# A change to a kernel

A Trainium2 kernel in raw Bass. Each change is traced through the code before it is run; then its result is given, and at the end why.

## The inputs

From the reference program:

~~~python
D_MODEL = 1024
BATCH = 1
SEQ = 1024
DEPTH = 2
DEC_BATCH = 8
DEC_SEQ = 1
PAST_LEN = 2048
PAGE_SIZE = 128
N_META = 16
QBLK = 128
N_BUCKETS = 32
MAX_DIST = 128
EPS = 1e-6
A_HEADS = 8
A_KV = 2
A_GROUP = A_HEADS // A_KV
A_DH = 64
A_DV = 2 * A_DH
A_WIDTH = A_HEADS * A_DV
B_HEADS = 4
B_DK = 128
B_DV = 128
B_WIDTH = B_HEADS * B_DV
B_QKV = 2 * B_HEADS * B_DK + B_WIDTH
CONV_W = 4
GDN_CHUNK = 64
C_HEADS = 8
C_KV = 2
C_GROUP = C_HEADS // C_KV
C_DH = 128
C_WIDTH = C_HEADS * C_DH
IDX_HEADS = 8
IDX_DIM = 64
TOPK_MAX = 256
N_BIAS_HEADS = A_HEADS
N_EVEN = (DEPTH + 1) // 2
N_ODD = DEPTH // 2
EVEN_COLS = (A_HEADS * 2 * A_DH, A_KV * 2 * A_DH, A_KV * A_DV, A_WIDTH, B_QKV, B_WIDTH, B_HEADS, B_HEADS)
ODD_COLS = (C_HEADS * C_DH, C_KV * C_DH, C_KV * C_DH, C_WIDTH, IDX_HEADS * IDX_DIM, IDX_DIM, IDX_HEADS)
kernel_name = 'hybrid_diffattn_gdn_dsa_step'
~~~

The reference program's inputs, by name, type and shape:

~~~text
x_prompt: float32 [1, 1024, 1024]
x_sample: float32 [8, 1, 1024]
cache_a_k: float32 [1, 160, 128, 2, 2, 64]
cache_a_v: float32 [1, 160, 128, 2, 128]
state_b_s: float32 [1, 8, 4, 128, 128]
state_b_conv: float32 [1, 8, 3, 1536]
cache_c_k: float32 [1, 160, 128, 2, 128]
cache_c_v: float32 [1, 160, 128, 2, 128]
cache_c_idx: float32 [1, 160, 128, 64]
page_table: int32 [8, 16]
meta: float32 [16, 1024]
bias_table: float32 [32, 8]
final_norm: float32 [1024]
norm_e: float32 [1, 1024]
w_in_e: float32 [1, 1024, 4616]
w_out_e: float32 [1, 1536, 1024]
lam_q1: float32 [1, 64]
lam_k1: float32 [1, 64]
lam_q2: float32 [1, 64]
lam_k2: float32 [1, 64]
subln_a: float32 [1, 128]
conv_b: float32 [1, 4, 1536]
a_log_b: float32 [1, 4]
dt_bias_b: float32 [1, 4]
norm_b: float32 [1, 128]
norm_o: float32 [1, 1024]
w_in_o: float32 [1, 1024, 3144]
w_out_o: float32 [1, 1024, 1024]
~~~

## The kernel

This version passes the check below. Parts that the changes do not touch are left out, as marked.

~~~python
from contextlib import ExitStack
import numpy as np
import concourse.bass as bass
import concourse.mybir as mybir
F32 = mybir.dt.float32
I32 = mybir.dt.int32
BF16 = mybir.dt.bfloat16
ALU = mybir.AluOpType
ACT = mybir.ActivationFunctionType
AX = mybir.AxisListType.X
P = 128
D = 1024
KC = D // P
N_META, SEQ, NB = 16, 1024, 8
L = N_META + SEQ
T = L + NB
FULL = L // P
TAIL = L - FULL * P
LAST = T - FULL * P
NT = FULL + 1
EPS = 1e-6
PAGE, N_PAGES = 128, 16
PAST = PAGE * N_PAGES
H, KV, G = 8, 2, 4
LAM_INIT = 0.8 - 0.6
B_H = 4
CONV = 4
TOPK = 256
NEG = -1e30
SAMPLE_ROW = 32
SLICES = [(0, 350), (350, 350), (700, 348)]
FAR = FULL * P + P - 1
BIAS_W = FAR + P
TOK_K, TOK_V, TOK_G, TOK_R = 0, 256, 512, 1536
TOK_W = 1536 + 520
KV_COLS = [(1024, 512, TOK_K, False)]
GATE_COLS = [(1536, 512, TOK_G, True), (2048, 512, TOK_G + 512, True)]
REST_0 = [(4096, 512, TOK_R, True), (4608, 8, TOK_R + 512, False)]
REST_1 = [(3072, 72, TOK_R, False)]
MID = 2560
def row_view(ap):
    return ap.rearrange("(o n) -> o n", o=1)
# ... lines 43 to 47 left out
class Steps:
    def __init__(self, eng, sem, base=0):
        self.eng, self.sem, self.base, self.n = eng, sem, base, 0
    def after(self, ins):
        self.n += 1
        ins.then_inc(self.sem, 1)
        self.eng.wait_ge(self.sem, self.base + self.n)
def alone(eng, m):
    eng.sem_inc(m.s_idle, 1)
def load_rows(nc, m, io, tag, next_load=None):
    rows_in = m.sem(f"{tag}_rows_in")
    with nc.Block() as block:
        @block.sync
        def _(sp):
            xp = io["x_prompt"].rearrange("b s d -> (b s) d")
            xs = io["x_sample"].rearrange("b s d -> (b s) d")
            first = P - N_META
            sp.dma_start(m.h[0:N_META, 0, :], io["meta"]).then_inc(rows_in, 16)
            sp.dma_start(m.h[N_META:P, 0, :], xp[0:first, :]).then_inc(rows_in, 16)
            body = xp[first:first + (FULL - 1) * P, :].rearrange("(t p) d -> p t d", p=P)
            sp.dma_start(m.h[:, 1:FULL, :], body).then_inc(rows_in, 16)
            sp.dma_start(m.h[0:TAIL, FULL, :], xp[SEQ - TAIL:SEQ, :]).then_inc(rows_in, 16)
            sp.dma_start(m.h[TAIL:LAST, FULL, :], xs).then_inc(rows_in, 16)
# ... lines 71 to 92 stand in the diff
        squares = E(nc.sbuf_tensor(f"{tag}_squares", [P, D], F32))
        ss = E(nc.sbuf_tensor(f"{tag}_ss", [P, NT], F32))
        rstd = E(nc.sbuf_tensor(f"{tag}_rstd", [P, NT], F32))
        scaled = E(nc.sbuf_tensor(f"{tag}_scaled", [P, 2, D], F32))
        gain_t = E(nc.sbuf_tensor(f"{tag}_gain", [P, KC], F32))
        gain_in, root, sq_step, scaled_ready, turned, copied, inverse = (
            m.sem(f"{tag}_{x}") for x in ("gain_in", "root", "sq_step", "scaled", "turned", "copied", "inverse"))
        with nc.Block() as block:
            @block.scalar
            def _(act):
                with nc.allow_non_contiguous_dma(reason="a gain vector onto partitions"):
                    act.dma_start(gain_t[:], gain.rearrange("(c p) -> p c", p=P)).then_inc(gain_in, 16)
                own_steps = Steps(act, sq_step)
                for t in range(NT):
                    r = P if t < FULL else LAST
                    own_steps.after(nc.scalar.activation(squares[0:r], m.h[0:r, t, :], ACT.Square,
                                                         accum_out=ss[0:r, t:t + 1]))
                nc.scalar.activation(rstd[:, 0:FULL], ss[:, 0:FULL], ACT.Sqrt, scale=1.0 / D,
                                     bias=m.eps[:, 0:1])
                nc.scalar.activation(rstd[0:LAST, FULL:NT], ss[0:LAST, FULL:NT], ACT.Sqrt, scale=1.0 / D,
                                     bias=m.eps[0:LAST, 0:1]).then_inc(root, 1)
                act.wait_ge(inverse, 1)
                def tile(t, turn, slot, r):
                    act.wait_ge(turned, t + 1)
                    alone(act, m)
                    nc.scalar.activation(scaled[0:r, slot], m.h[0:r, bass.ds(t, 1), :], ACT.Copy,
                                         scale=rstd[0:r, bass.ds(t, 1)]).then_inc(scaled_ready, 1)
                over_tiles(act, tile)
            @block.vector
            def _(dve):
# ... lines 123 to 127 left out
                def tile(t, turn, slot, r):
                    dve.wait_ge(turned, t + 3)
                    src = m.ps[:, 2 * slot:2 * slot + 2, :].rearrange("p a (b c) -> p (a b) c", c=P)[:, :, 0:r]
# ... lines 131 to 135 left out
            def _(pe):
                pe.sem_inc(turned, 2)
                def tile(t, turn, slot, r):
                    pe.wait_ge(scaled_ready, t + 1)
                    pe.wait_ge(copied, t + 1)
                    for c in range(KC):
                        bank, at = 2 * slot + c // 4, (c % 4) * P
                        last = nc.tensor.transpose(m.ps[:, bank, at:at + r], scaled[0:r, slot, c * P:(c + 1) * P],
                                                   m.ident[0:r, 0:r])
                    last.then_inc(turned, 1)
                over_tiles(pe, tile)
# ... lines 147 to 149 left out
        def _(sp):
            for program in sync:
                program(sp)
        @block.tensor
        def _(pe):
            for program in tensor:
                program(pe)
        @block.scalar
        def _(act):
            for program in scalar:
                program(act)
        @block.vector
        def _(dve):
            for program in vector:
                program(dve)
def token_programs(own, nc, m, w, groups, tok, tag, two=True, spare=None):
    starts = [sum(g[1] for g in groups[:j]) for j in range(len(groups))]
    width = sum(g[1] for g in groups)
    by_act = [j for j, g in enumerate(groups) if g[3] or not two]
    by_dve = [j for j in range(len(groups)) if j not in by_act]
    n_act, n_dve = len(by_act), len(by_dve)
# ... lines 171 to 177 left out
    E = own.enter_context
    own_width = width - (groups[-1][1] if spare is not None else 0)
    wt = E(nc.sbuf_tensor(f"{tag}_w", [P, KC, own_width], F32))
    weights = [wt[:, :, a:a + g[1]] if a < own_width else spare for a, g in zip(starts, groups)]
    rows = E(nc.sbuf_tensor(f"{tag}_rows", [P, 2, KC, P], F32))
    stage = E(nc.sbuf_tensor(f"{tag}_stage", [P, 2, width], F32))
    w_in = [m.sem(f"{tag}_w_in{j}") for j in range(len(groups))]
    rows_ready, product, act_out, dve_out = (
        m.sem(f"{tag}_{x}") for x in ("rows", "product", "act_out", "dve_out"))
    stored = [m.sem(f"{tag}_stored{s}") for s in range(2)]
    wr = w.rearrange("(c p) n -> p c n", p=P)
# ... lines 189 to 231 left out
    def vector(dve):
        if n_dve:
            dve.sem_inc(dve_out, n_dve)
            def tile(t, turn, slot, r):
                for j in by_dve:
                    dve.wait_ge(product, len(groups) * t + j + 1)
                    if j == by_dve[0]:
                        dve.wait_ge(stored[slot], per_tile * (turn + 1))
                    nc.vector.tensor_copy(stage[0:r, slot, starts[j]:starts[j] + groups[j][1]],
                                          m.ps[0:r, j, 0:groups[j][1]]).then_inc(dve_out, 1)
            over_tiles(dve, tile)
    def tensor(pe):
        def tile(t, turn, slot, r):
            pe.wait_ge(rows_ready, t + 1)
            for j, g in enumerate(groups):
                pe.wait_ge(w_in[j], 16)
                if j in by_act:
                    pe.wait_ge(act_out, n_act * t + by_act.index(j) + 1)
                else:
                    pe.wait_ge(dve_out, n_dve * t + by_dve.index(j) + 1)
                for c in range(KC):
                    last = nc.tensor.matmul(m.ps[0:r, j, 0:g[1]], rows[:, slot, c, 0:r],
                                            weights[j][:, c, :],
                                            start=(c == 0), stop=(c == KC - 1))
# ... lines 256 to 277 stand in the diff
    def load(sp):
        def turn(n, i, part):
            for s in range(2):
# ... lines 281 to 287 stand in the diff
            for s in range(2):
                pe.wait_ge(w_in[s], 16 * n + 16)
                for j in range(2):
                    for k, (t0, tn) in enumerate(SLICES):
                        pe.wait_ge(first_out if j == 0 else second_out, NS * (2 * n + s) + k + 1)
                        for c in range(KC):
                            last = nc.tensor.matmul(m.ps[:, NS * j + k, 0:tn],
                                                    wring[:, s, c, j * P:(j + 1) * P],
                                                    m.actT[:, c, t0:t0 + tn],
                                                    start=(c == 0), stop=(c == KC - 1))
                        last.then_inc(product, 1)
        over_turns(pe, turn)
    def evacuate(eng, tiles, copy):
        for j in tiles:
            eng.sem_inc(first_out if j == 0 else second_out, NS)
        def turn(n, i, part):
            for s in range(2):
                for j in tiles:
                    for k, (t0, tn) in enumerate(SLICES):
                        eng.wait_ge(product, credit + NS * (2 * (2 * n + s) + j) + k + 1)
                        copy(part[2][:, bass.ds(4 * i + 2 * s + j, 1), t0:t0 + tn],
                             m.ps[:, NS * j + k, 0:tn]).then_inc(first_out if j == 0 else second_out, 1)
        over_turns(eng, turn)
# ... lines 311 to 320 left out
def feature_units(own, nc, m, w, first, dest, tag):
    tiles = dest.shape[1]
    NS = len(SLICES)
    wring = own.enter_context(nc.sbuf_tensor(f"{tag}_w", [P, 2, KC, 2 * P], F32))
    w_in = [m.sem(f"{tag}_w_in{s}") for s in range(2)]
    product, copied = m.sem(f"{tag}_product"), m.sem(f"{tag}_copied")
    wr = w.rearrange("(c p) n -> p c n", p=P)
# ... lines 328 to 343 left out
    def copy(act, u):
        t0, tn = SLICES[u % NS]
        act.wait_ge(product, u + 1)
        nc.scalar.activation(dest[:, u // NS, t0:t0 + tn], m.ps[:, u % (2 * NS), 0:tn], ACT.Copy,
                             scale=64 ** -0.5).then_inc(copied, 1)
    return load, make, copy
def gate_programs(own, nc, m, io):
    NG = NT + NB
    E = own.enter_context
# ... lines 353 to 357 left out
    cleared, raw_in, magnitude, exps, step = (m.sem("dg_" + n) for n in
                                              ("cleared", "raw_in", "magnitude", "exps", "step"))
    def load(sp):
        c0 = TOK_R + 512
# ... lines 362 to 380 left out
        steps = Steps(dve, step)
# ... lines 382 to 386 left out
        steps.after(nc.vector.scalar_tensor_tensor(out=x[:], in0=x[:], scalar=0.0, in1=e[:], op0=ALU.max,
                                                   op1=ALU.add))
        steps.after(nc.vector.scalar_tensor_tensor(out=m.gates[:, :, 0:4], in0=x[:], scalar=-1.0,
                                                   in1=head(rate[:]), op0=ALU.mult, op1=ALU.mult))
# ... lines 391 to 393 left out
def convolve_and_normalise(nc, m, io):
    NF, NQK = 12, 2 * B_H
    NS = len(SLICES)
    with ExitStack() as own:
        E = own.enter_context
# ... lines 399 to 403 left out
        past_in, turned, copied, conv_out, conv_step, sample_out, silued, stored = (
            m.sem("cv_" + x) for x in ("past_in", "turned", "copied", "out", "step", "sample", "silued", "stored"))
        taps = NB * 3
        sq = E(nc.sbuf_tensor("l2_sq", [P, 2, T], F32))
        root = E(nc.sbuf_tensor("l2_root", [P, 2, T], F32))
        epsq = E(nc.sbuf_tensor("l2_epsq", [P, 1], F32))
        squared, summed, rooted, scaled, inverse, eps_set = (
            m.sem("l2_" + x) for x in ("squared", "summed", "rooted", "scaled", "inverse", "eps_set"))
# ... lines 412 to 528 left out
        E = own.enter_context
        sb = lambda name, shape: E(nc.sbuf_tensor("dp_" + name, shape, F32))
# ... lines 531 to 533 left out
        gu, far, decay, low_up = mats("gu", 1), mats("far", 1), mats("decay", 1), mats("low_up", 2)
# ... lines 535 to 554 left out
        ps = lambda g, bank, k0, k1, r, c: m.ps[:, 4 * g + bank, :].rearrange("p (k h c) -> p k h c", k=2, h=HG)[
            0:r, k0:k1, :, 0:c]
        part = lambda t, g, k0, k1, r, c: t[0:r, g, k0:k1, :, 0:c]
# ... lines 558 to 635 left out
                    def copy(g, dst, src, out):
                        nc.scalar.copy(dst, src).then_inc(s[g][out], 1)
# ... lines 638 to 846 left out
def delta_samples(nc, m, io):
    NS_ = NB * B_H
    with ExitStack() as own:
        E = own.enter_context
        sb = lambda name, shape: E(nc.sbuf_tensor("ds_" + name, shape, F32))
# ... lines 852 to 859 left out
        with nc.Block() as block:
            @block.sync
            def _(sp):
                sp.dma_start(S[:], io["state_b_s"][0].rearrange("b h k v -> k (b h) v")).then_inc(s["in_"], 16)
                sp.dma_start(gate[:], m.tok[L:T, TOK_R:TOK_R + 512]).then_inc(s["in_"], 16)
                with nc.allow_non_contiguous_dma(reason="a gain vector onto partitions"):
                    sp.dma_start(norm_g[:], io["norm_b"].rearrange("o p -> p o")).then_inc(s["in_"], 16)
                sp.wait_ge(s["state_out"], NB)
                sp.dma_start(io["sb_s"][0].rearrange("b h k v -> k (b h) v"), S[:]).then_inc(s["stored"], 16)
                sp.wait_ge(s["stored"], 16)
            @block.scalar
            def _(act):
                nc.scalar.activation(eg[:], m.gates[:, NT:NT + NB, 0:4], ACT.Exp).then_inc(s["eg_out"], 1)
                act.wait_ge(s["o_mm"], 1)
                nc.scalar.copy(o[:], m.ps[:, 3, 0:NS_].rearrange("p (b h) -> p b h", h=B_H))
                nc.scalar.activation(osq[:], m.ps[:, 3, 0:NS_], ACT.Square).then_inc(s["osq_out"], 1)
                act.wait_ge(s["sum_mm"], 1)
                nc.scalar.activation(rs[:], m.ps[:, 4, 0:NS_], ACT.Sqrt, scale=1.0 / P, bias=m.eps[:, 0:1])\
                    .then_inc(s["rs_out"], 1)
# ... lines 879 to 902 left out
            def _(dve):
# ... lines 904 to 910 left out
                n0 = steps.n
                wide = lambda ap: ap.rearrange("p b h -> p h b").to_broadcast([P, B_H, P])
                eye = m.ident[:].rearrange("p (o c) -> p o c", o=1).to_broadcast([P, B_H, P])
                with dve.Fori(0, NB) as b:
# ... lines 915 to 920 left out
                    k = m.mixT[:, B_H:2 * B_H, bass.ds(L + b, 1)].to_broadcast([P, B_H, P])
                    steps.after(nc.vector.tensor_tensor(ku[:], m.ps[:, 1, :].rearrange("p (h c) -> p h c", h=B_H), k,
                                                        ALU.mult))
                    nc.vector.tensor_tensor(sample, sample, ku[:], ALU.add).then_inc(s["state_out"], 1)
                steps = Steps(dve, s["own_step"], 2 * NB + n0)
                dve.wait_ge(s["osq_out"], 1)
                steps.after(nc.vector.tensor_scalar(o[:], o[:], norm_g[:, 0:1], None, ALU.mult))
                dve.wait_ge(s["gate_mm"], 1)
                steps.after(nc.vector.tensor_tensor(o[:], o[:], m.ps[:, 5, 0:NS_].rearrange("p (h b) -> p b h", b=NB),
                                                    ALU.mult))
                dve.wait_ge(s["rs_out"], 1)
# ... lines 932 to 987 stand in the diff
        k = E(nc.sbuf_tensor(f"{tag}_k", [P, NT, KV * P], F32))
        kv_in, turned, cleared = (m.sem(f"{tag}_{x}") for x in ("in", "turned", "cleared"))
        with nc.Block() as block:
            @block.sync
            def _(sp):
                sp.wait_ge(cleared, 1)
                for dst, c0 in ((k, TOK_K), (m.v, TOK_V)):
                    src = tok[:, c0:c0 + KV * P]
                    sp.dma_start(dst[:, 0:FULL, :], src[0:FULL * P].rearrange("(t p) c -> p t c", p=P))\
                        .then_inc(kv_in, 16)
                    sp.dma_start(dst[0:LAST, FULL, :], src[FULL * P:T]).then_inc(kv_in, 16)
                sp.wait_ge(kv_in, 64)
            @block.tensor
            def _(pe):
                pe.wait_ge(kv_in, 64)
                for g in range(KV):
                    for t in range(NT):
                        r = P if t < FULL else LAST
                        last = nc.tensor.transpose(m.ps[:, 3 * g + t // 4, t % 4 * P:t % 4 * P + r],
                                                   k[0:r, t, g * P:(g + 1) * P], m.ident[0:r, 0:r])
                last.then_inc(turned, 1)
            @block.vector
            def _(dve):
                dve.memset(m.v[:, FULL, :], 0.0).then_inc(cleared, 1)
                dve.wait_ge(turned, 1)
                for g in range(KV):
                    for j in range(3):
                        n = min(512, T - 512 * j)
                        nc.vector.tensor_copy(m.kT[:, g, 512 * j:512 * j + n], m.ps[:, 3 * g + j, 0:n])
# ... lines 1017 to 1022 left out
        self.groups = [(a, min(4, self.nb - a)) for a in range(0, self.nb, 4)]
def pipeline(first, last, stages):
    for k in range(first, last + max(lag for _, lag in stages)):
        for stage, lag in stages:
            if first <= k - lag < last:
                stage(k - lag)
def prompt_attention(nc, m, tok, diff, out_gain):
# ... lines 1030 to 1032 left out
    NEAR = 2 * P
    with ExitStack() as own:
        E = own.enter_context
        sb = lambda name, shape: E(nc.sbuf_tensor(f"{tag}_{name}", shape, F32))
        bias = sb("bias", [P, H, NEAR])
# ... lines 1038 to 1046 left out
        gain = sb("gain", [P, 1])
# ... lines 1048 to 1059 left out
        for n, (p, _) in enumerate(heads):
# ... lines 1061 to 1295 left out
                    steps = Steps(dve, s["step"], 2 * p.t)
# ... lines 1297 to 1317 left out
        E = own.enter_context
        sb = lambda name, shape: E(nc.sbuf_tensor(f"{tag}_{name}", shape, F32))
        bias, gate = sb("bias", [R, KV, NEAR]), sb("gate", [R, KV, P])
# ... lines 1321 to 1324 left out
        gain, sel = sb("gain", [P, 1]), sb("sel", [TAIL, R])
# ... lines 1326 to 1332 left out
            def _(sp):
                sp.dma_start(sel[:], m.sel_tail).then_inc(s["sel_in"], 16)
                for r in range(TAIL):
                    rows = slice(r * G, r * G + G)
                    at = FAR - P - r
                    sp.dma_start(bias[rows], m.bias[:, at:at + NEAR].rearrange("(k j) e -> j k e", j=G))\
                        .then_inc(s["bias_in"], 16)
                if diff:
                    with nc.allow_non_contiguous_dma(reason="a gain vector onto partitions"):
                        sp.dma_start(gain[:], out_gain.rearrange("o p -> p o")).then_inc(s["gain_in"], 16)
            @block.gpsimd
            def _(pool):
                for n in range(KV):
                    for c in range(NC):
                        kind = c if diff else 2
                        last = nc.gpsimd.tensor_tensor(by_head(q[:, n, c, :]), m.qT[:, G * n:G * n + G, q0:q0 + TAIL],
                                                       m.halves_wide[:, kind:kind + 1, 0:TAIL]
                                                       .to_broadcast([P, G, TAIL]), ALU.mult)
                    last.then_inc(s["q_ready"], 1)
# ... lines 1352 to 1451 left out
                steps = Steps(dve, s["step"])
# ... lines 1453 to 1466 left out
    COLS = 32
# ... lines 1468 to 1475 left out
        E = own.enter_context
        sb = lambda name, shape: E(nc.sbuf_tensor(f"{tag}_{name}", shape, F32))
        qz = sb("qz", [P, NB * KV, COLS])
        pages = sb("pages", [P, RING, N_PAGES, KV * P])
# ... lines 1480 to 1485 left out
        part = sb("part", [P, 2, KV * P])
        mx, den, parity = sb("mx", [R, 2]), sb("den", [R, 2]), sb("parity", [R, 2])
        o, osq, rs = sb("o", [P, NO]), sb("osq", [P, NO]), sb("rs", [P, NO])
        gain = sb("gain", [P, 1])
# ... lines 1490 to 1534 left out
            def _(pool):
                for u in range(UNITS):
                    load_unit(pool, u, POOL_PAGES, pool_in)
# ... lines 1538 to 1647 left out
                steps = Steps(dve, s["step"])
# ... lines 1649 to 1661 left out
                nc.vector.tensor_scalar(prob[:], prob[:], den[:, 0:1], None, ALU.mult).then_inc(s["scaled"], 1)
# ... lines 1663 to 1694 left out
        E = own.enter_context
        wt = E(nc.sbuf_tensor(f"{tag}_w", [P, chunks, D], F32))
        rows = E(nc.sbuf_tensor(f"{tag}_rows", [P, 2, chunks, P], F32))
        rows_ready, product, added = (m.sem(f"{tag}_{x}") for x in ("rows", "product", "added"))
        w_in = [[m.sem(f"{tag}_w_in{j}{k}") for k in range(2)] for j in range(2)]
        half = chunks // 2
        with nc.Block() as block:
            @block.sync
            def _(sp):
                for j in range(2):
                    for k in range(2):
                        quarter = slice(half * k, half * k + half), slice(512 * j, 512 * j + 512)
                        sp.dma_start(wt[:, quarter[0], quarter[1]],
                                     w.rearrange("(c p) n -> p c n", p=P)[:, quarter[0], quarter[1]])\
                            .then_inc(w_in[j][k], 16)
            @block.scalar
            def _(act):
                act.sem_inc(product, 4)
                def tile(t, turn, slot, r):
                    act.wait_ge(product, 2 * t + 2)
                    nc.scalar.copy(rows[:, slot, :, 0:r], m.actT[:, 0:chunks, bass.ds(t * P, r)])\
                        .then_inc(rows_ready, 1)
                over_tiles(act, tile)
# ... lines 1718 to 1732 left out
            def _(dve):
                dve.sem_inc(added, 2)
                def tile(t, turn, slot, r):
                    dve.wait_ge(product, 2 * t + 6)
                    h = m.h[0:r, bass.ds(t, 1), :].rearrange("p o (a b) -> p (o a) b", b=512)
                    nc.vector.tensor_tensor(h, h, m.ps[0:r, 2 * slot:2 * slot + 2, :], ALU.add).then_inc(added, 1)
                over_tiles(dve, tile)
# ... lines 1740 to 1743 left out
        def _(sp):
            full = m.h_dram[0:FULL * P, :].rearrange("(t p) d -> p t d", p=P)
            pairs = [(full, m.h[:, 0:FULL, :]), (m.h_dram[FULL * P:T, :], m.h[0:LAST, FULL, :])]
            for dram, sbuf in pairs:
                sp.dma_start(*((dram, sbuf) if save else (sbuf, dram))).then_inc(moved, 16)
            sp.wait_ge(moved, 32)
# ... lines 1750 to 1752 left out
        def _(sp):
            for out, r0, r1, c0, c1 in outs:
                sp.dma_start(out, tok[r0:r1, c0:c1]).then_inc(m.s_out, 16)
                m.n_out += 1
def index_scores(nc, m, io):
    HI, PAIRS, COLS, RB = 8, NB // 2, 32, 16
    SP_PAGES = 9
    with ExitStack() as own:
        E = own.enter_context
        sb = lambda name, shape: E(nc.sbuf_tensor("ix_" + name, shape, F32))
        k2, w, causal = sb("k2", [P, NT, P]), sb("w", [P, NT, 8]), sb("causal", [P, P])
        r = sb("relu", [P, 4, L])
        pages = sb("pages", [P, PAIRS, N_PAGES, PAGE])
# ... lines 1766 to 1814 left out
            def _(pool):
                for p in range(PAIRS):
                    for q in range(2):
                        for j in range(SP_PAGES, N_PAGES):
                            load_page(pool, p, q, j, s["pages_pool"])
# ... lines 1820 to 1919 left out
                    nc.vector.tensor_tensor(d, d, causal[0:R, 0:R], ALU.add).then_inc(s["step"], 1)
                dve.wait_ge(s["step"], len(tiles))
# ... lines 1922 to 1937 left out
def choose(nc, m, io):
# ... lines 1939 to 1941 left out
    with ExitStack() as own:
        E = own.enter_context
        sb = lambda name, shape, dt=F32: E(nc.sbuf_tensor("ch_" + name, shape, dt))
# ... lines 1945 to 1952 left out
        bits_in, step, loop_step, found, restored, marked, written = (
            m.sem("ch_" + x) for x in ("bits_in", "step", "loop", "found", "restored", "marked", "written"))
# ... lines 1955 to 2013 left out
        f_load, f_pe, f_act, _, f_out = feature_programs(own, nc, m, w, [(0, H, m.qT)], "pf1", False, float(P) ** -0.5)
        spare = m.actT[:, KC:12, :].rearrange("p a b -> p (a b)")[:, 0:KC * 512].rearrange("p (c n) -> p c n", c=KC)
        t_load, t_store, t_pe, t_act, _ = token_programs(own, nc, m, w, GATE_COLS + KV_COLS, m.tok1, "ptg", False,
                                                         spare)
# ... lines 2018 to 2020 left out
        E = own.enter_context
        gain = E(nc.sbuf_tensor("fn_gain", [P, D], F32))
        squares = E(nc.sbuf_tensor("fn_sq", [P, D], F32))
        y = E(nc.sbuf_tensor("fn_y", [P, NT, D], F32))
        ss, rstd = E(nc.sbuf_tensor("fn_ss", [P, NT], F32)), E(nc.sbuf_tensor("fn_rstd", [P, NT], F32))
# ... lines 2026 to 2041 left out
            def _(dve):
                dve.wait_ge(gain_in, 16)
                dve.wait_ge(root, 1)
                steps = Steps(dve, step)
                for t in range(NT):
                    r = rows(t)
                    steps.after(nc.vector.reciprocal(rstd[0:r, t:t + 1], rstd[0:r, t:t + 1]))
                    nc.vector.scalar_tensor_tensor(out=y[0:r, t], in0=m.h[0:r, t], scalar=rstd[0:r, t:t + 1],
                                                   in1=gain[0:r], op0=ALU.mult, op1=ALU.mult).then_inc(y_out, 1)
# ... lines 2051 to 2115 left out
def build(nc, io):
    with ExitStack() as ctx:
# ... lines 2118 to 2122 left out
        def sem(name):
            in_use.append(nc.alloc_semaphore(name=name))
            return in_use[-1]
        def recycle():
            nc.clear_and_free_semaphores(in_use)
            in_use.clear()
            nc.all_engine_barrier()
        m.sem = sem
        dram = lambda name, shape: nc.dram_tensor(name, shape, F32, kind="Internal").ap()
        m.tok, m.tok1 = dram("tok_rows", (T, TOK_W)), dram("tok_rows_1", (T, TOK_W))
        m.h_dram = dram("h_rows", (T, D))
        m.bias = dram("bias_rows", (H, BIAS_W))
        m.sel_tail = io["c_sel_tail"]
        m.causal, m.bits, m.next_bits, m.flip = io["c_causal"], io["c_bits"], io["c_next_bits"], io["c_flip"]
        m.ps = E(nc.psum_tensor("banks", [P, 8, 512], F32))
        m.ident = E(nc.sbuf_tensor("ident", [P, P], F32))
        m.ones = E(nc.sbuf_tensor("ones", [P, P], F32))
        m.eps = E(nc.sbuf_tensor("eps", [P, 1], F32))
        m.halves = E(nc.sbuf_tensor("halves", [P, 3], F32))
        m.halves_wide = E(nc.sbuf_tensor("halves_wide", [P, 3, P], F32))
# ... lines 2143 to 2157 stand in the diff
                                          io["sa_v"].rearrange("a b l k d -> (a b l) (k d)")))
        with ExitStack() as layer:
            m.qT = layer.enter_context(nc.sbuf_tensor("a_qT", [P, H, T], F32))
# ... lines 2161 to 2167 stand in the diff
            recycle()
            m.kT = layer.enter_context(nc.sbuf_tensor("a_kT", [P, KV, T], F32))
            m.v = layer.enter_context(nc.sbuf_tensor("a_v", [P, NT, KV * P], F32))
            load_kv(nc, m, m.tok, "kv0")
            prompt_attention(nc, m, m.tok, True, io["subln_a"])
            last_tile_attention(nc, m, m.tok, True, io["subln_a"])
            sample_attention(nc, m, io, m.tok, True, io["cache_a_k"],
                             io["cache_a_v"][0].rearrange("n t a b -> n t (a b)"), io["subln_a"])
        recycle()
        with ExitStack() as scope:
            load, store, pe, act, dve = token_programs(scope, nc, m, io["w_in_o"][0], REST_1, m.tok1, "pt1")
# ... lines 2179 to 2184 left out
        with ExitStack() as layer:
            E1 = layer.enter_context
            m.qT = E1(nc.sbuf_tensor("c_qT", [P, H, T], F32))
# ... lines 2188 to 2241 left out
~~~

## The check

Each version is built for the chip and then run in the instruction-level simulator with its race detector on. The run must end, and the outputs must be finite and agree with the reference within bounds. A version can fail by a data race, a semaphore race, a deadlock, NaN or inf, wrong values, a read of memory that it has not written, or a refusal by the build. The simulator fills memory that was never written with NaN and refuses most reads of bytes that still belong to an earlier tile.

## Change 1, to the kernel above

~~~diff
--- before.py
+++ after.py
@@ -71,22 +71,228 @@
             if next_load:
                 next_load(sp)
             sp.wait_ge(rows_in, 16 * 5)
-def load_constants(nc, m, io):
-    consts_in = m.sem("consts_in")
-    with nc.Block() as block:
-        @block.sync
-        def _(sp):
-            sp.dma_start(m.ident[:], io["c_ident"]).then_inc(consts_in, 16)
-            sp.dma_start(m.pages[:], row_view(io["page_table"].rearrange("a b -> (a b)"))).then_inc(consts_in, 16)
-            sp.dma_start(m.halves[:], io["c_halves"]).then_inc(consts_in, 16)
-            sp.wait_ge(consts_in, 48)
-        @block.vector
-        def _(dve):
-            dve.memset(m.ones[:], 1.0)
-            dve.memset(m.eps[:], EPS)
-            dve.wait_ge(consts_in, 48)
-            nc.vector.tensor_copy(m.halves_wide[:], m.halves[:].rearrange("p (c o) -> p c o", o=1)
+def tile_rows(t):
+    return P if t < FULL else LAST
+def front(nc, m, io, w, tok, next_load):
+    groups = KV_COLS + GATE_COLS + REST_0
+    NG = len(groups)
+    starts = [sum(g[1] for g in groups[:j]) for j in range(NG)]
+    width = sum(g[1] for g in groups)
+    by_act = [j for j, g in enumerate(groups) if g[3]]
+    by_dve = [j for j, g in enumerate(groups) if not g[3]]
+    n_act, n_dve = len(by_act), len(by_dve)
+    COLS = 32
+    TURN_BANK, BIAS_BANK = 6, 5
+    with ExitStack() as own:
+        E = own.enter_context
+        sb = lambda name, shape: E(nc.sbuf_tensor("fr_" + name, shape, F32))
+        h, wt, stage = sb("h", [P, NT, D]), sb("w", [P, KC, width]), sb("stage", [P, 2, width])
+        scaled, ss, rstd, gain = sb("scaled", [P, 2, D]), sb("ss", [P, NT]), sb("rstd", [P, NT]), sb("gain", [P, KC])
+        buckets, table, farthest = sb("buckets", [33, BIAS_W]), sb("table", [33, H]), sb("far", [32, H])
+        bias, vec, dots = sb("bias", [H, BIAS_W]), sb("vec", [P, 4, 64]), sb("dots", [P, 2])
+        names = ("ident_in halves_in pages_in gain_in bias_in consts squared root inverse scaled turned copied product "
+                 "act_out dve_out table_out bias_mm bias_out dots_step dots_out lam_exp lam_step bias_stored stored_last")
+        s = {x: m.sem("fr_" + x) for x in names.split()}
+        rows_in = [m.sem(f"fr_rows_in{t}") for t in range(NT)]
+        w_in = [[m.sem(f"fr_w_in{j}_{k}") for k in range(2)] for j in range(NG)]
+        stored = [m.sem(f"fr_stored{k}") for k in range(2)]
+        weights = [wt[:, :, a:a + g[1]] for a, g in zip(starts, groups)]
+        parts = [(a, min(512, BIAS_W - a)) for a in range(0, BIAS_W, 512)]
+        xp, xs = io["x_prompt"].rearrange("b s d -> (b s) d"), io["x_sample"].rearrange("b s d -> (b s) d")
+        first = P - N_META
+        spot = lambda t, j: COLS * (j % 4) if t == FULL else 0
+        place = lambda t, j: slice(spot(t, j), spot(t, j) + tile_rows(t))
+        with nc.Block() as block:
+            @block.sync
+            def _(sp):
+                wr = w.rearrange("(c p) n -> p c n", p=P)
+                sp.dma_start(m.ident[:], io["c_ident"]).then_inc(s["ident_in"], 16)
+                for j, g in enumerate(groups):
+                    for k in range(2):
+                        half = slice(KC // 2 * k, KC // 2 * k + KC // 2)
+                        sp.dma_start(weights[j][:, half, :], wr[:, half, g[0]:g[0] + g[1]]).then_inc(w_in[j][k], 16)
+                next_load(sp)
+                for t in range(FULL):
+                    if t == 3:
+                        sp.wait_ge(s["bias_out"], len(parts))
+                        sp.dma_start(m.bias, bias[:]).then_inc(s["bias_stored"], 16)
+                    sp.wait_ge(s["act_out"], n_act * (t + 1))
+                    sp.wait_ge(s["dve_out"], n_dve * (t + 1))
+                    sp.dma_start(tok[t * P:t * P + P, 0:width], stage[:, t % 2, :]).then_inc(stored[t % 2], 16)
+                sp.wait_ge(s["act_out"], n_act * NT)
+                sp.wait_ge(s["dve_out"], n_dve * NT)
+                for j, g in enumerate(groups):
+                    sp.dma_start(tok[FULL * P:T, g[2]:g[2] + g[1]],
+                                 stage[place(FULL, j), FULL % 2, starts[j]:starts[j] + g[1]])\
+                        .then_inc(s["stored_last"], 16)
+                for k in range(2):
+                    sp.wait_ge(stored[k], 16 * (FULL // 2))
+                sp.wait_ge(s["stored_last"], 16 * NG)
+                sp.wait_ge(s["bias_stored"], 16)
+            @block.gpsimd
+            def _(pool):
+                with nc.allow_non_contiguous_dma(reason="a gain vector onto partitions"):
+                    pool.dma_start(gain[:], io["norm_e"][0].rearrange("(c p) -> p c", p=P)).then_inc(s["gain_in"], 16)
+                pool.dma_start(m.halves[:], io["c_halves"]).then_inc(s["halves_in"], 16)
+                pool.dma_start(m.pages[:], row_view(io["page_table"].rearrange("a b -> (a b)")))\
+                    .then_inc(s["pages_in"], 16)
+                pool.dma_start(buckets[:], io["c_buckets"]).then_inc(s["bias_in"], 16)
+                pool.dma_start(table[0:32], io["bias_table"]).then_inc(s["bias_in"], 16)
+                pool.dma_start(farthest[:], io["bias_table"][31:32, :].to_broadcast([32, H])).then_inc(s["bias_in"], 16)
+                for j, v in enumerate((io["lam_q1"], io["lam_k1"], io["lam_q2"], io["lam_k2"])):
+                    pool.dma_start(vec[:, j], v.to_broadcast([P, 64])).then_inc(s["bias_in"], 16)
+                pool.wait_ge(s["pages_in"], 16)
+            @block.tensor
+            def _(pe):
+                def turn(t):
+                    r = tile_rows(t)
+                    pe.wait_ge(s["scaled"], t + 1)
+                    if t:
+                        pe.wait_ge(s["copied"], t)
+                    for c in range(KC):
+                        last = nc.tensor.transpose(m.ps[:, TURN_BANK + c // 4, (c % 4) * P:(c % 4) * P + r],
+                                                   scaled[0:r, t % 2, c * P:(c + 1) * P], m.ident[0:r, 0:r])
+                    last.then_inc(s["turned"], 1)
+                def free(t, j):
+                    if t:
+                        out, mine = (s["act_out"], by_act) if j in by_act else (s["dve_out"], by_dve)
+                        pe.wait_ge(out, len(mine) * (t - 1) + mine.index(j) + 1)
+                def project(t):
+                    pe.wait_ge(s["copied"], t + 1)
+                    for j, g in enumerate(groups):
+                        free(t, j)
+                        for c in range(KC):
+                            if t == 0 and c % (KC // 2) == 0:
+                                pe.wait_ge(w_in[j][2 * c // KC], 16)
+                            last = nc.tensor.matmul(m.ps[:, j, 0:g[1]], m.actT[:, c, t * P:t * P + P],
+                                                    weights[j][:, c, :], start=(c == 0), stop=(c == KC - 1))
+                        last.then_inc(s["product"], 1)
+                def project_last():
+                    pe.wait_ge(s["copied"], NT)
+                    for js in (range(4), range(4, NG)):
+                        for j in js:
+                            free(FULL, j)
+                        for c in range(KC):
+                            for j in js:
+                                last = nc.tensor.matmul(m.ps[place(FULL, j), j, 0:groups[j][1]],
+                                                        m.actT[:, c, FULL * P:T], weights[j][:, c, :],
+                                                        start=(c == 0), stop=(c == KC - 1))
+                                if c == KC - 1:
+                                    last.then_inc(s["product"], 1)
+                pe.wait_ge(s["ident_in"], 16)
+                turn(0)
+                turn(1)
+                for t in range(FULL):
+                    project(t)
+                    if t + 2 < NT:
+                        turn(t + 2)
+                    if t == 1:
+                        pe.wait_ge(s["table_out"], 1)
+                        for k, (a, n) in enumerate(parts):
+                            if k:
+                                pe.wait_ge(s["bias_out"], k)
+                            nc.tensor.matmul(m.ps[0:H, BIAS_BANK, 0:n], table[:], buckets[:, a:a + n], start=True,
+                                             stop=True).then_inc(s["bias_mm"], 1)
+                project_last()
+            @block.scalar
+            def _(act):
+                act.dma_start(h[0:N_META, 0, :], io["meta"]).then_inc(rows_in[0], 16)
+                act.dma_start(h[N_META:P, 0, :], xp[0:first, :]).then_inc(rows_in[0], 16)
+                for t in range(1, FULL):
+                    act.dma_start(h[:, t, :], xp[t * P - N_META:t * P - N_META + P, :]).then_inc(rows_in[t], 16)
+                act.dma_start(h[0:TAIL, FULL, :], xp[SEQ - TAIL:SEQ, :]).then_inc(rows_in[FULL], 16)
+                act.dma_start(h[TAIL:LAST, FULL, :], xs).then_inc(rows_in[FULL], 16)
+                def stats(t):
+                    r = tile_rows(t)
+                    act.wait_ge(rows_in[t], 32 if t in (0, FULL) else 16)
+                    if t >= 2:
+                        act.wait_ge(s["turned"], t - 1)
+                    nc.scalar.activation(scaled[0:r, t % 2], h[0:r, t, :], ACT.Square, accum_out=ss[0:r, t:t + 1])\
+                        .then_inc(s["squared"], 1)
+                    act.wait_ge(s["squared"], t + 1)
+                    nc.scalar.activation(rstd[0:r, t:t + 1], ss[0:r, t:t + 1], ACT.Sqrt, scale=1.0 / D,
+                                         bias=m.eps[0:r, 0:1]).then_inc(s["root"], 1)
+                def scale(t):
+                    r = tile_rows(t)
+                    act.wait_ge(s["inverse"], t + 1)
+                    nc.scalar.activation(scaled[0:r, t % 2], h[0:r, t, :], ACT.Copy, scale=rstd[0:r, t:t + 1])\
+                        .then_inc(s["scaled"], 1)
+                def evacuate(t):
+                    for j in by_act:
+                        act.wait_ge(s["product"], NG * t + j + 1)
+                        if j == by_act[0] and t >= 2:
+                            act.wait_ge(stored[t % 2], 16 * (t // 2))
+                        nc.scalar.activation(stage[place(t, j), t % 2, starts[j]:starts[j] + groups[j][1]],
+                                             m.ps[place(t, j), j, 0:groups[j][1]], ACT.Silu).then_inc(s["act_out"], 1)
+                act.wait_ge(s["consts"], 1)
+                for t in range(2):
+                    stats(t)
+                    scale(t)
+                for t in range(NT):
+                    if t + 2 < NT:
+                        stats(t + 2)
+                        scale(t + 2)
+                    if t == 1:
+                        act.wait_ge(s["dots_out"], 1)
+                        nc.scalar.activation(dots[:], dots[:], ACT.Exp).then_inc(s["lam_exp"], 1)
+                    evacuate(t)
+            @block.vector
+            def _(dve):
+                V = nc.vector
+                dve.memset(m.ones[:], 1.0)
+                dve.memset(m.eps[:], EPS).then_inc(s["consts"], 1)
+                dve.memset(table[32:33], NEG)
+                def inverse(t):
+                    r = tile_rows(t)
+                    dve.wait_ge(s["root"], t + 1)
+                    V.reciprocal(rstd[0:r, t:t + 1], rstd[0:r, t:t + 1]).then_inc(s["inverse"], 1)
+                def copy(t):
+                    r = tile_rows(t)
+                    dve.wait_ge(s["turned"], t + 1)
+                    src = m.ps[:, TURN_BANK:TURN_BANK + 2, :].rearrange("p a (b c) -> p (a b) c", c=P)[:, :, 0:r]
+                    g = gain[:].rearrange("p (c o) -> p c o", o=1).to_broadcast([P, KC, r])
+                    V.tensor_tensor(m.actT[:, 0:KC, t * P:t * P + r], src, g, ALU.mult).then_inc(s["copied"], 1)
+                def evacuate(t):
+                    for j in by_dve:
+                        dve.wait_ge(s["product"], NG * t + j + 1)
+                        if j == by_dve[0] and t >= 2:
+                            dve.wait_ge(stored[t % 2], 16 * (t // 2))
+                        V.tensor_copy(stage[place(t, j), t % 2, starts[j]:starts[j] + groups[j][1]],
+                                      m.ps[place(t, j), j, 0:groups[j][1]]).then_inc(s["dve_out"], 1)
+                def bias_table():
+                    dve.wait_ge(s["bias_in"], 112)
+                    V.tensor_tensor(table[0:32], table[0:32], farthest[:], ALU.subtract).then_inc(s["table_out"], 1)
+                    steps = Steps(dve, s["dots_step"])
+                    for j in range(2):
+                        steps.after(V.tensor_tensor(vec[:, 2 * j], vec[:, 2 * j], vec[:, 2 * j + 1], ALU.mult))
+                        last = V.tensor_reduce(dots[:, j:j + 1], vec[:, 2 * j], AX, ALU.add)
+                    last.then_inc(s["dots_out"], 1)
+                    dve.wait_ge(s["halves_in"], 16)
+                    V.tensor_copy(m.halves_wide[:], m.halves[:].rearrange("p (c o) -> p c o", o=1)
                                   .to_broadcast([P, 3, P]))
+                def bias_out():
+                    for k, (a, n) in enumerate(parts):
+                        dve.wait_ge(s["bias_mm"], k + 1)
+                        V.tensor_copy(bias[:, a:a + n], m.ps[0:H, BIAS_BANK, 0:n]).then_inc(s["bias_out"], 1)
+                    dve.wait_ge(s["lam_exp"], 1)
+                    V.tensor_tensor(m.lam[:], dots[:, 1:2], dots[:, 0:1], ALU.subtract).then_inc(s["lam_step"], 1)
+                    dve.wait_ge(s["lam_step"], 1)
+                    V.tensor_scalar(m.lam[:], m.lam[:], -LAM_INIT, None, ALU.add)
+                inverse(0)
+                dve.wait_ge(s["gain_in"], 16)
+                copy(0)
+                inverse(1)
+                copy(1)
+                for t in range(NT):
+                    if t + 2 < NT:
+                        inverse(t + 2)
+                    if t == 0:
+                        bias_table()
+                    evacuate(t)
+                    if t + 2 < NT:
+                        copy(t + 2)
+                    if t == 1:
+                        bias_out()
 def norm_and_turn(nc, m, gain, tag):
     with ExitStack() as own:
         E = own.enter_context
@@ -256,22 +462,24 @@
                 last.then_inc(product, 1)
         over_tiles(pe, tile)
     return load, store, tensor, scalar, vector
-def project_features(nc, m, w, parts, tag):
+def project_features(nc, m, w, parts, tag, ready=None):
     with ExitStack() as own:
-        load, pe, act, dve, _ = feature_programs(own, nc, m, w, parts, tag, True)
+        load, pe, act, dve, _ = feature_programs(own, nc, m, w, parts, tag, True, ready=ready)
         run(nc, [load], [pe], [act], [dve])
-def feature_programs(own, nc, m, w, parts, tag, two, scale=1.0):
+def load_pair(eng, w, c0, dst, landed):
+    eng.dma_start(dst, w.rearrange("(c p) n -> p c n", p=P)[:, :, c0:c0 + 2 * P]).then_inc(landed, 16)
+def feature_programs(own, nc, m, w, parts, tag, two, scale=1.0, ready=None):
     E = own.enter_context
-    wring = E(nc.sbuf_tensor(f"{tag}_w", [P, 2, KC, 2 * P], F32))
-    w_in = [m.sem(f"{tag}_w_in{s}") for s in range(2)]
+    wring = m.ring if ready else E(nc.sbuf_tensor(f"{tag}_w", [P, 2, KC, 2 * P], F32))
+    w_in = ready or [m.sem(f"{tag}_w_in{s}") for s in range(2)]
     product, first_out, second_out = (m.sem(f"{tag}_{x}") for x in ("product", "first_out", "second_out"))
     credit = 4 * len(SLICES)
     wr = w.rearrange("(c p) n -> p c n", p=P)
     NS = len(SLICES)
-    def over_turns(eng, body):
+    def over_turns(eng, body, skip=0):
         base = 0
         for part in parts:
-            with eng.Fori(0, part[1] // 4) as i:
+            with eng.Fori(0 if base else skip, part[1] // 4) as i:
                 body(base + i, i, part)
             base += part[1] // 4
         return base
@@ -281,7 +489,7 @@
                 sp.wait_ge(product, 2 * NS * (2 * n + s + 1))
                 sp.dma_start(wring[:, s], wr[:, :, bass.ds(part[0] + i * 4 * P + s * 2 * P, 2 * P)])\
                     .then_inc(w_in[s], 16)
-        over_turns(sp, turn)
+        over_turns(sp, turn, 1 if ready else 0)
     def tensor(pe):
         pe.sem_inc(product, credit)
         def turn(n, i, part):
@@ -932,56 +1140,6 @@
                 steps.after(nc.vector.reciprocal(rs[:], rs[:]))
                 out = m.actT[:, H:H + B_H, L:T].rearrange("p h b -> p b h")
                 nc.vector.tensor_tensor(out, o[:], rs[:].rearrange("p (b h) -> p b h", h=B_H), ALU.mult)
-def bias_rows(nc, m, io):
-    with ExitStack() as own:
-        E = own.enter_context
-        buckets = E(nc.sbuf_tensor("br_buckets", [33, BIAS_W], F32))
-        table = E(nc.sbuf_tensor("br_table", [33, H], F32))
-        farthest = E(nc.sbuf_tensor("br_far", [32, H], F32))
-        rows = E(nc.sbuf_tensor("br_rows", [H, BIAS_W], F32))
-        vec = E(nc.sbuf_tensor("br_vec", [P, 4, 64], F32))
-        dots = E(nc.sbuf_tensor("br_dots", [P, 2], F32))
-        names = "in_ table_out mm rows_out stored dots_out lam_exp step"
-        s = {x: m.sem("br_" + x) for x in names.split()}
-        parts = [(a, min(512, BIAS_W - a)) for a in range(0, BIAS_W, 512)]
-        with nc.Block() as block:
-            @block.sync
-            def _(sp):
-                sp.dma_start(buckets[:], io["c_buckets"]).then_inc(s["in_"], 16)
-                sp.dma_start(table[0:32], io["bias_table"]).then_inc(s["in_"], 16)
-                sp.dma_start(farthest[:], io["bias_table"][31:32, :].to_broadcast([32, H])).then_inc(s["in_"], 16)
-                for j, v in enumerate((io["lam_q1"], io["lam_k1"], io["lam_q2"], io["lam_k2"])):
-                    sp.dma_start(vec[:, j], v.to_broadcast([P, 64])).then_inc(s["in_"], 16)
-                sp.wait_ge(s["rows_out"], 1)
-                sp.dma_start(m.bias, rows[:]).then_inc(s["stored"], 16)
-                sp.wait_ge(s["stored"], 16)
-            @block.vector
-            def _(dve):
-                steps = Steps(dve, s["step"])
-                dve.memset(table[32:33], NEG)
-                dve.wait_ge(s["in_"], 112)
-                nc.vector.tensor_tensor(table[0:32], table[0:32], farthest[:], ALU.subtract).then_inc(s["table_out"], 1)
-                for j in range(2):
-                    steps.after(nc.vector.tensor_tensor(vec[:, 2 * j], vec[:, 2 * j], vec[:, 2 * j + 1], ALU.mult))
-                    last = nc.vector.tensor_reduce(dots[:, j:j + 1], vec[:, 2 * j], AX, ALU.add)
-                last.then_inc(s["dots_out"], 1)
-                dve.wait_ge(s["mm"], 1)
-                for j, (a, n) in enumerate(parts):
-                    last = nc.vector.tensor_copy(rows[:, a:a + n], m.ps[0:H, j, 0:n])
-                last.then_inc(s["rows_out"], 1)
-                dve.wait_ge(s["lam_exp"], 1)
-                steps.after(nc.vector.tensor_tensor(m.lam[:], dots[:, 1:2], dots[:, 0:1], ALU.subtract))
-                nc.vector.tensor_scalar(m.lam[:], m.lam[:], -LAM_INIT, None, ALU.add)
-            @block.scalar
-            def _(act):
-                act.wait_ge(s["dots_out"], 1)
-                nc.scalar.activation(dots[:], dots[:], ACT.Exp).then_inc(s["lam_exp"], 1)
-            @block.tensor
-            def _(pe):
-                pe.wait_ge(s["table_out"], 1)
-                for j, (a, n) in enumerate(parts):
-                    last = nc.tensor.matmul(m.ps[0:H, j, 0:n], table[:], buckets[:, a:a + n], start=True, stop=True)
-                last.then_inc(s["mm"], 1)
 def load_kv(nc, m, tok, tag):
     with ExitStack() as own:
         E = own.enter_context
@@ -2143,15 +2301,14 @@
         m.pages = E(nc.sbuf_tensor("pages", [1, NB * N_PAGES], I32))
         m.lam = E(nc.sbuf_tensor("lam", [P, 1], F32))
         m.actT = E(nc.sbuf_tensor("actT", [P, 12, T], F32))
-        load_constants(nc, m, io)
-        bias_rows(nc, m, io)
-        with ExitStack() as scope:
-            load, store, pe, act, dve = token_programs(scope, nc, m, io["w_in_e"][0], KV_COLS + GATE_COLS + REST_0,
-                                                       m.tok, "pt0")
-            m.h = scope.enter_context(nc.sbuf_tensor("h_in", [P, NT, D], F32))
-            load_rows(nc, m, io, "ld0", load)
-            norm_and_turn(nc, m, io["norm_e"][0], "n0")
-            run(nc, [store], [pe], [act], [dve])
+        m.ring = m.actT[:, KC:12, :].rearrange("p a b -> p (a b)")[:, 0:4 * KC * P]\
+            .rearrange("p (s c n) -> p s c n", s=2, c=KC)
+        pf0_in = [E(nc.semaphore(f"pf0_w_in{k}")) for k in range(2)]
+        def load_mix_weights(sp):
+            for k in range(2):
+                load_pair(sp, io["w_in_e"][0], MID + 2 * P * k, m.ring[:, k], pf0_in[k])
+        front(nc, m, io, io["w_in_e"][0], m.tok, load_mix_weights)
+        recycle()
         store_kv(nc, m, m.tok, kv_outputs(io["pa_k"].rearrange("a b l k c d -> (a b l) (k c d)"),
                                           io["pa_v"].rearrange("a b l k d -> (a b l) (k d)"),
                                           io["sa_k"].rearrange("a b l k c d -> (a b l) (k c d)"),
@@ -2161,7 +2318,7 @@
             with ExitStack() as delta:
                 m.mixT = delta.enter_context(nc.sbuf_tensor("b_qkvT", [P, 12, T], F32))
                 m.gates = delta.enter_context(nc.sbuf_tensor("b_gates", [P, NT + NB, 8], F32))
-                project_features(nc, m, io["w_in_e"][0], [(MID, 12, m.mixT)], "pf0")
+                project_features(nc, m, io["w_in_e"][0], [(MID, 12, m.mixT)], "pf0", pf0_in)
                 convolve_and_normalise(nc, m, io)
                 delta_prompt(nc, m, io)
                 delta_samples(nc, m, io)
~~~

### Trace

**1.** Hunks in order.
- `load_constants` is removed and `front` added. It uses PSUM banks 0-4 (products), 5 (bias), 6-7 (transposes); SBUF `fr_*`; 45 semaphores through `m.sem`.
- `project_features` and `feature_programs` gain `ready`: ring `m.ring`, semaphores `pf0_in`, and `over_turns(sp, turn, 1)`. `load_pair` is added.
- `bias_rows` is removed.
- `build`: `m.ring` is a view of `actT` chunks 8-11. `front` and `recycle()` replace the old start. The pf0 call passes `pf0_in`.

**2.** Constants: FULL=8, TAIL=16, LAST=24, NT=9, T=1048. NG=5, with widths 512, 512, 512, 512, 8 and starts 0, 512, 1024, 1536, 2048. These equal the token columns, so `tok[..., 0:width]` with width 2056 matches TOK_W. `by_act`=[1,2,3] and `by_dve`=[0,4]. BIAS_W=1151+128=1279, giving three bias parts of 512, 512, 255.

**3.** Do all rows reach `h`? Tile t takes `xp[t*P - N_META:...]`; t=7 ends at row 1008, which is SEQ-TAIL. Tile 0 and tile 8 each have two DMAs, and `32 if t in (0, FULL)` waits for both in full. Closed.

**4.** Slots of `scaled`. `stats(t)` overwrites slot t%2 with squares after `act.wait_ge(s["turned"], t - 1)`. For t=2 that is turned>=1, so turn(0) has read slot 0; for t=8 it is turned>=7, so turn(6) is finished. Sqrt waits for `squared`, reciprocal for `root`, scale for `inverse`, and PE for `scaled`. `m.eps` is written before `consts`, which ACT awaits. Each link is a completion increment.

**5.** Transpose banks 6-7. turn(t) waits `copied` >= t, so copy(t-1) has read them; copy(t) waits turned>=t+1. `ident_in` precedes turn(0), and `gain_in` precedes copy(0). At t=8, r=24, and copy reads `[:, :, 0:r]`, exactly the columns transposed. Closed by `pe.wait_ge(s["copied"], t)`.

**6.** Could the three in-order programs deadlock? First trips:
- ACT: stats0, scale0, stats1, scale1, stats2, scale2, evacuate0.
- DVE: inverse0, copy0, inverse1, copy1, inverse2, bias_table, evacuate0, copy2.
- PE: turn0, turn1, project0, turn2, project1, turn3, bias.

scale0 needs inverse0, which needs stats0. copy0 needs turn0, which needs scale0. scale1 needs inverse1, which stands after copy0, already possible. inverse2 needs stats2, which needs turned>=1 and its row load. project0 needs copied>=1 and the weights. turn2 needs scaled>=3 and copied>=2. evacuate0 needs products 1-5, and copy2 follows with turned>=3. No cycle appears.

Trip t=1: ACT runs stats3 and scale3, then Exp after `dots_out` (set in DVE trip 0), then evacuate1. project1 needs the tile 0 evacuations. turn3 needs scaled>=4 and copied>=3. DVE evacuate1 precedes copy3, and neither waits on the bias matmuls. `bias_out` follows copy3, while PE alternates bias part k with `bias_out` >= k. `lam_exp` was issued before ACT's evacuate1.

A middle trip, t=4: stats6 needs turned>=5, and turn4 ran after project2. evacuate4 needs stored[0]>=32, from store 2. Store 3 comes after bias_out=3, set in DVE trip 1, before evacuate5 needs it. The last turn is t=6 giving turn(8); project_last then needs copied>=9, and copy(8) is in DVE trip 6. No cycle.

**7.** Product banks. `free(t,j)` waits for the evacuation of tile t-1: for t=1, j=3 act_out>=3; for t=8, j=4 dve_out>=2*7+1+1=16. All evacuation waits are `NG*t+j+1`, in issue order. The Trainium skill's TensorE page says matmuls complete in program order, so a cumulative count is sound. Can two engines meet in one bank? ACT only touches 1-3, DVE 0, 4, 5, 6, 7, and PE rewrites each only after its wait. No collision.

**8.** The last tile. `spot` gives partitions 0, 32, 64, 96 and 0 for j=0..4, each 24 rows long. Is an output at 96:120 legal? The TensorE page allows column tiles at 0/32/64/96, and 24 fits one 32-wide strip. The interleaved groups have separate banks 0-3, so one group's `start` clears only its own bank, per the PSUM page. Increments come only at c==7, in order j=0..3, then j=4: product 41 to 45. ACT waits 42, 43, 44; DVE 41 and 45. Source and stage use the same `place`, and the five final stores read the same rows. Nothing unwritten is read.

**9.** `stage` reuse. Evacuation at t>=2 waits `16*(t // 2)` on stored[t%2]: t=8 waits 64, after stores 0, 2, 4, 6. ACT and DVE each wait before their first group. Store t+2 cannot be issued until those waits have passed, so two DMAs never share one count in flight. SP ends on 64, 64, `16 * NG`=80 and `bias_stored`, so no store outlives the memory.

**10.** Weights: each half waits at 16 when t==0, with `2*c//KC` being 0 at c=0 and 1 at c=4. Later tiles reuse resident weights. Closed.

**11.** Bias and lambda, replacing `bias_rows`. Seven DMAs make 112, and `bias_in` is awaited in full. Row 32 of `table` is memset earlier in DVE order, and its DVE queue is strict FIFO; `table_out` follows after the subtraction. Is `buckets` ordered for PE? Yes, through bias_in and table_out. `m.halves` is awaited before `halves_wide`; pages are awaited on Pool. `dots` passes DVE, ACT, DVE with `dots_out` and `lam_exp`; `m.lam` has its own `lam_step`.

**12.** Prefetch ring. Chunks 8-11 hold 4*1048=4192 elements; the view takes 4096=2*8*256. `copy` writes only chunks 0-7, so the ring DMA overlaps nothing in `front`. The printed calls before pf0 do not write it either. `load_pair` columns MID and MID+256 equal turn 0's s=0 and s=1.

**13.** Does skipping a turn break counts? PE waits `16*n+16`: n=0 is met by the prefetch. SP's i runs 1..2, waiting product 18 and 24 at n=1; credit 12 plus 6 means slot 0's six units are done. PE read slot 0 only after w_in>=16, so the next increment cannot meet an earlier wait. The other programs keep skip=0. `pf0_in` comes from `E(nc.semaphore(...))`, not `in_use`, so `recycle()` does not clear it under the pending DMA.

**14.** Space. The old scope held weights 65792, rows 8192, stage 16448, h 36864, squares 4096, scaled 8192 and small tensors: about 139.6 KB. `front` holds 36864+65792+16448+8192+5116+5116 plus about 1200: 138.7 KB. This is no growth, and pf0 loses its separate ring. `m.h` ends with its old scope, so dropping it removes nothing that remained live.

**15.** Nothing followed to a fault. The riskiest access is the prefetched `m.ring` DMA crossing `recycle()`; its reader is closed by `pe.wait_ge(w_in[s], 16 * n + 16)` on a semaphore outside the cleared list. The next is the packed last tile, closed by matching `place` slices at legal column starts. Remaining doubt lies in unprinted lines around semaphore ownership and builder handling of those column tiles. The forecast is a pass.

Verdict before the run: it passes the check (chance of passing: 87 in 100).

### Result

The version passed the check. It also gave the right result on a Trainium2 chip.

## Why change 1 passed

A near version failed with a semaphore race:

~~~text
SemaphoreRace: PE (I-139) waits for semaphore $137 fr_w_in0 >= 16, which can be met by SP (I-53) (incremented it to 16) and also by SP (I-54) (incremented it to 32): on hardware the wait may pass after either.
~~~

From that version to this one:

~~~diff
--- before.py
+++ after.py
@@ -95,5 +95,5 @@
         s = {x: m.sem("fr_" + x) for x in names.split()}
         rows_in = [m.sem(f"fr_rows_in{t}") for t in range(NT)]
-        w_in = [m.sem(f"fr_w_in{j}") for j in range(NG)]
+        w_in = [[m.sem(f"fr_w_in{j}_{k}") for k in range(2)] for j in range(NG)]
         stored = [m.sem(f"fr_stored{k}") for k in range(2)]
         weights = [wt[:, :, a:a + g[1]] for a, g in zip(starts, groups)]
@@ -111,5 +111,5 @@
                     for k in range(2):
                         half = slice(KC // 2 * k, KC // 2 * k + KC // 2)
-                        sp.dma_start(weights[j][:, half, :], wr[:, half, g[0]:g[0] + g[1]]).then_inc(w_in[j], 16)
+                        sp.dma_start(weights[j][:, half, :], wr[:, half, g[0]:g[0] + g[1]]).then_inc(w_in[j][k], 16)
                 next_load(sp)
                 for t in range(FULL):
@@ -164,5 +164,5 @@
                         for c in range(KC):
                             if t == 0 and c % (KC // 2) == 0:
-                                pe.wait_ge(w_in[j], 16 if c == 0 else 32)
+                                pe.wait_ge(w_in[j][2 * c // KC], 16)
                             last = nc.tensor.matmul(m.ps[:, j, 0:g[1]], m.actT[:, c, t * P:t * P + P],
                                                     weights[j][:, c, :], start=(c == 0), stop=(c == KC - 1))
~~~

The easiest place to break is the weight load. SP issues two `dma_start` halves per group with no wait between them. PE wants to begin a group once only the first half has landed. The line that keeps this right is `w_in = [[m.sem(f"fr_w_in{j}_{k}") for k in range(2)] for j in range(NG)]`. Each half increments `w_in[j][k]`, and PE waits `pe.wait_ge(w_in[j][2 * c // KC], 16)`, so index 0 is used at c=0 and index 1 at c=4. Sixteen is then the whole of one transfer.

In the near version both halves incremented `w_in[j]`, and PE waited `16 if c == 0 else 32`. The message names `fr_w_in0 >= 16` with I-53 and I-54; only the two halves of group 0 increment that semaphore, and I-139 is the c=0 wait, the only one on it for 16. The rule comes from the message (either increment may meet the wait) and from the Trainium skill's DMA page: two DMAs in flight sharing a semaphore can fill a count before the earlier one has fully landed. On a chip the first matmuls could therefore read stale weights (the near version there: not run).

The shared counters `rows_in[0]`, `rows_in[FULL]` and `bias_in` are safe because they are awaited only at their full totals, 32, 32 and 112.

The trace in hindsight. The forecast was right. The deciding step is 10: "each half waits at 16 when t==0", with indices 0 and 1, matches the code. It closed quickly, without stating that the separate semaphores are what prevents the race; step 9 does apply that principle to `stored`. Steps 12 and 13 rested partly on left-out lines for the interval before pf0. The run settles for this version the doubts about semaphore ownership across `recycle()` and the packed column tiles, in the simulator and on the chip.

To carry over. When a change splits a load into several DMAs so that compute can start on the first, check that no wait for part of the total is on a semaphore that a later DMA, ordered neither after that wait nor after the completion of the DMAs it counts, also increments; give each part its own semaphore or wait for the full total.
